# A change to a kernel

A Trainium2 kernel in raw Bass. Each change is traced through the code before it is run; then its result is given, and at the end why.

## The inputs

From the reference program:

~~~python
D_MODEL = 1024
BATCH = 1
SEQ = 256
DEPTH = 2
CHUNK = 64
Q_BLOCK = 128
MLA_HEADS = 8
MLA_NOPE = 64
MLA_ROPE = 32
MLA_V = 64
Q_LORA = 384
KV_LORA = 256
ROPE_THETA = 10000.0
SB_HEADS = 8
SB_DIM = 64
C_HEADS = 16
C_DIM = 64
LEFT_CHUNKS = 8
BAND = (LEFT_CHUNKS + 1) * CHUNK
REL_CLIP = 256
D_FF = -(-8 * D_MODEL // (3 * 256)) * 256
EVEN_IN = Q_LORA + KV_LORA + MLA_ROPE + 3 * SB_HEADS * SB_DIM
MIX_EVEN = MLA_HEADS * MLA_V + SB_HEADS * SB_DIM
MIX_ODD = C_HEADS * C_DIM
N_EVEN = (DEPTH + 1) // 2
N_ODD = DEPTH // 2
RMS_EPS = 1e-6
DEPTH_2 = 1
N_META = 16
D_CONV = D_MODEL
CONV_WIDTH = 31
N_HEADS = 8
HEAD_DIM = 128
N_KV_HEADS = 2
N_IDX_HEADS = 8
IDX_DIM = 64
TOPK_MAX = 256
D_FF_2 = 2816
FFN_CONV_WIDTH = 3
EPS = 1e-6
META_BONUS = 1e30
COLS = (
    2 * D_CONV,
    N_HEADS * HEAD_DIM,
    N_KV_HEADS * HEAD_DIM,
    N_KV_HEADS * HEAD_DIM,
    N_IDX_HEADS * IDX_DIM,
    IDX_DIM,
    N_IDX_HEADS,
    2 * D_MODEL,
)
D_IN_PROJ = sum(COLS)
def setup_inputs(seed=0):
    out = dict(first_inputs(seed))
    for name, value in second_inputs(seed + 1).items():
        if name != "x":
            out[name + "_2"] = value
    return out
def setup_inputs(seed=0):
    import zlib
    import numpy as np
    out = dict(_drawn_inputs(seed))
    spreads = {}
    factors = {'ev_g_cq': 5.797,
     'ev_g_ckv': 4.306,
     'od_rel_bias': 9.857,
     'conv_ln_g_2': 2.795,
     'conv_ln_b_2': 8.0,
     'conv_dw_b_2': 8.0,
     'ffn_dw_b_2': 8.0}
    for name, (base, spread) in spreads.items():
        noise = np.random.default_rng([zlib.crc32(name.encode()), seed]).standard_normal(out[name].shape)
        drawn = base * np.exp(spread * noise) if base else spread * noise
        out[name] = __import__('jax').numpy.asarray(drawn.astype(out[name].dtype))
    for name, factor in factors.items():
        out[name] = (out[name] * factor).astype(out[name].dtype)
    return out
~~~

## The kernel

This version passes the check below. Parts that the changes do not touch are left out, as marked.

~~~python
from contextlib import ExitStack
import numpy as np
import concourse.bass as bass
from concourse import mybir
F32 = mybir.dt.float32
F32R = mybir.dt.float32r
BF16 = mybir.dt.bfloat16
ACT = mybir.ActivationFunctionType
ALU = mybir.AluOpType
AX = mybir.AxisListType.X
P = 128
SEQ, D, META = 256, 1024, 16
T1, T2 = SEQ, SEQ + META
KT = D // P
DFF = 2816
FT = DFF // P
UC = 256
UNIT = KT * UC
RING, AHEAD, RAW = 4, 2, 4
EPS = 1e-6
MLA_H, NOPE, ROPE_D, VD = 8, 64, 32, 64
QL, KVL = 384, 256
SB_H, C_H, HD = 8, 16, 64
DH, KVH, IH, ID = 128, 2, 8, 64
TOPK = min(256, T2 // 4)
CONV_W, CHUNK = 31, 64
NEG, LOWEST, BONUS = -1e30, -3e38, 1e30
DOWN_KT = [(0, 6), (6, 6), (12, 5), (17, 5)]
# ... lines 29 to 35 left out
GAINS = {}
for _name, _rows in (("mix", 16), ("ffn", 16), ("final", 8), ("cq", 3), ("ckv", 2), ("mix2", 8),
                     ("ln_g", 8), ("ln_b", 8), ("dw_b", 8), ("ffn2", 8), ("final2", 8)):
    GAINS[_name] = (sum(r for _, r in GAINS.values()), _rows)
GAIN_ROWS = sum(r for _, r in GAINS.values())
def shape_constants():
# ... lines 42 to 48 left out
    def tables(dim, n):
        half = dim // 2
        inv = np.float32(10000.0) ** (-np.arange(0, dim, 2, dtype=np.float32) / np.float32(dim))
        ang = np.arange(n, dtype=np.float32)[:, None] * inv[None, :].astype(np.float32)
        rows = (np.arange(P) % dim) % half
# ... lines 54 to 64 left out
    where, at = {}, 0
    for name, a in parts.items():
        where[name] = (at, a.shape[1])
# ... lines 68 to 73 left out
class Phase:
    def __init__(self, plan, units, body, group=1, dmas=None, peel=0, pairs=4, widths=None, first=0):
        self.u0, self.units, self.body, self.group = plan["units"], units, body, group
        self.turns, self.rest = divmod(units, body)
        self.peel, self.pairs, self.first = peel, pairs, first
        self.groups = body // group
        self.used = list(plan["used"])
        self.dmas = dmas or [1] * units
        self.widths = widths or [UNIT] * units
        plan["units"] += units
        for n, d in enumerate(self.dmas):
            plan["loads"][(self.u0 + n) % RAW] += 16 * d
        for n in range(units // group):
            plan["used"][n % self.groups % pairs] += 1
        self.used_after = list(plan["used"])
        plan["phases"].append(self)
    def steps(self, eng):
        looped = self.turns - self.peel if self.turns - self.peel - self.first > 1 else 0
        for i in range(self.first if looped else 0):
            for k in range(self.body):
                yield i, k
        if looped:
            with eng.Fori(self.first, looped) as i:
                for k in range(self.body):
                    yield i, k
        for i in range(looped, self.turns):
            for k in range(self.body):
                yield i, k
        for k in range(self.rest):
            yield self.turns, k
    def unit(self, i, k):
        return i * self.body + (self.u0 + k)
    def pair(self, k):
        return k // self.group % self.groups % self.pairs
    def used_before(self, i, k):
        per_turn = max(1, self.groups // self.pairs)
        return i * per_turn + (self.used[self.pair(k)] + k // self.group % self.groups // self.pairs)
def build(nc, x, ev_w_in, ev_g_cq, ev_w_uq, ev_g_ckv, ev_w_ukv, ev_w_out, od_w_qkv, od_rel_bias,
# ... lines 112 to 114 left out
          final_norm_g_2, constants, where, out, debug=None):
    ctx = ExitStack()
    sems = {}
    def sem(name):
        if name not in sems:
            sems[name] = ctx.enter_context(nc.semaphore(name))
        return sems[name]
    def sb(name, shape, dt=F32, scope=None):
        return (scope or ctx).enter_context(nc.sbuf_tensor(name, shape, dt))
    raw = [sb(f"raw{s}", [P, UNIT]) for s in range(RAW)]
    w_hi = [sb(f"w_hi{s}", [P, UNIT], F32R) for s in range(RING)]
    w_lo = [sb(f"w_lo{s}", [P, UNIT], F32R) for s in range(RING)]
    h = sb("h", [P, KT, T2])
    u_hi = sb("u_hi", [P, KT, T2], F32R)
    u_lo = sb("u_lo", [P, KT, T2], F32R)
    work = sb("work", [P, KT, T2])
    const = sb("const", [P, constants.shape[1]])
    masks = sb("masks", [P, 4, P], BF16)
    gains = sb("gains", [P, GAIN_ROWS])
    ffn_dw = sb("ffn_dw", [P, 2, 2 * FT * 2])
    conv_w = sb("conv_w", [P, KT, CONV_W])
# ... lines 136 to 138 left out
    rstd_tok = sb("rstd_tok", [P, 2])
    def c(name):
        at, n = where[name]
        return const[:, at:at + n]
    ident, wide_ones = c("ident"), c("ones")
    ones = wide_ones[:, 0:P]
# ... lines 145 to 156 stand in the diff
            lat_lo = sb("lat_lo", [P, 5, T1], F32R, scope=t)
        p1 = sb("p1", [P, 2, 512], scope=s)
        pt1 = sb("pt1", [P, 2, 1024], scope=s)
        stat1 = sb("stat1", [P, 4, 4, 3], scope=s)
        k_rope = sb("k_rope", [P, T1], scope=s)
# ... lines 162 to 220 left out
    o1 = o3 = work[:].rearrange("p a b -> p (a b)")[:, 0:2 * D].rearrange("p (b d) -> p b d", b=2)
# ... lines 222 to 226 left out
    above, equal = dots(0), dots(1)
    def biased_ap(e, b):
        return biased[:, e % 2, chk.cols[b]:chk.cols[b] + (b + 1) * P]
    ps = ctx.enter_context(nc.psum_tensor("ps", [P, 8, 512], F32))
    def paired(t):
        return t.rearrange("p (j t) n -> p j t n", t=2)
# ... lines 233 to 239 stand in the diff
    ph_down0 = Phase(plan, 16, 8, group=4, widths=DOWN_WIDTHS)
    ph_qk = Phase(plan, 8, 4, first=1)
    ph_v = Phase(plan, 4, 4)
    ph_out1 = Phase(plan, 4, 4, pairs=3)
    ph_ffn1 = Phase(plan, 2 * DFF // UC, 4, first=1)
    ph_down1 = Phase(plan, 16, 8, group=4, widths=DOWN_WIDTHS)
    ph_conv = Phase(plan, 8, 8, pairs=2)
    ph_idx = Phase(plan, 3, 3, dmas=[3, 1, 1], widths=[KT * (2 * ID + IH), UNIT, UNIT], pairs=2)
    ph_proj = Phase(plan, 6, 6, pairs=2)
    ph_gate = Phase(plan, 5, 5, pairs=2)
    ph_gate_b = Phase(plan, 3, 3, pairs=1)
# ... lines 251 to 256 left out
    landed, widths, count = [], [], [0] * RAW
    for ph in plan["phases"]:
# ... lines 259 to 262 left out
    raw_landed = [sem(f"raw_landed{n}") for n in range(RAW)]
    hi_done, lo_done, unit_done = sem("hi_done"), sem("lo_done"), sem("unit_done")
# ... lines 265 to 272 left out
        turns = range(ph.turns - ph.peel)
        return i, t, max(widths[t + j * ph.body] for j in turns)
    def split_hi(ph, i, k):
        if (u := split_unit(ph, i, k)) is None:
            return
# ... lines 278 to 298 stand in the diff
    def norm_act(name, src, nk, cols, dim, split=None):
        n = cols.stop - cols.start
        for kt in range(nk):
            square(src(kt), kt, n)
        norm_finish_act(name, nk, cols, dim, split)
    def norm_finish_act(name, nk, cols, dim, split=None):
        one, at, _ = norm_at[name]
        n = cols.stop - cols.start
        nc.scalar.wait_ge(sem("ss_done"), one + 1)
        nc.scalar.activation(log_ms[:, 0:n], ps[:, 7, 0:n], ACT.Ln, scale=1.0 / dim,
# ... lines 309 to 314 left out
    def norm_round_act(at, nk, n, hi):
        for kt in range(nk):
            nc.scalar.wait_ge(sem("un_done"), at + kt + 1)
            nc.scalar.activation(hi(kt), work[:, kt, 0:n], ACT.Copy).then_inc(sem("xh_done"), 1)
    def norm_pe(name, nk, n):
        at = norm_at[name][2]
        for kt in range(nk):
            nc.tensor.wait_ge(sem("sq_done"), at + kt + 1)
            mm = nc.tensor.matmul(ps[:, 7, 0:n], ones, work[:, kt, 0:n], start=kt == 0,
                                  stop=kt == nk - 1)
        mm.then_inc(sem("ss_done"), 1)
# ... lines 326 to 330 left out
    def fold_squares(name, n):
        for j in (1, 2, 3) if name in LATE else (1, 2):
            nc.gpsimd.wait_ge(sem("sq_done"), norm_at[name][2] + 2 * j + 2)
            wait(nc.gpsimd, sem("sq_folded"), folded[name] + j - 1)
            first = paired(work)[:, 0, :, 0:n]
            nc.gpsimd.tensor_tensor(first, first, paired(work)[:, j, :, 0:n], ALU.add).then_inc(sem("sq_folded"), 1)
    def square_sums(name, n):
# ... lines 338 to 344 left out
        mm.then_inc(sem("ss_done"), 1)
# ... lines 346 to 349 left out
        mm.then_inc(sem("ss_done"), 1)
    def late_roots(name):
        one = norm_at[name][0]
        nc.scalar.wait_ge(sem("ss_done"), one + 1)
# ... lines 354 to 357 left out
    split_at = {}
    for name, nk in (("mix0", KT), ("cq", 3), ("ckv", 2), ("o0", KT), ("ffn0", KT), ("mix1", KT),
                     ("o1", KT), ("ffn1", KT), ("mix2", KT), ("o2", KT), ("ln", KT),
                     ("merge", KT), ("ffn2", KT)):
        split_at[name] = xl_total[0]
        xl_total[0] += nk
    def norm_dve(name, src, gain, nk, n, split=None, into=None, roots=None):
        one = norm_at[name][0]
        g0 = GAINS[gain[0]][0] + gain[1]
        def lo(kt):
            nc.vector.wait_ge(sem("xh_done"), split_at[name] + kt + 1)
            nc.vector.tensor_tensor(split[1](kt), work[:, kt, 0:n], split[0](kt).bitcast(F32),
                                    ALU.subtract).then_inc(sem("xl_done"), 1)
        nc.vector.wait_ge(sem("rstd_done"), one + 1)
        for kt in range(nk):
            dst = work[:, kt, 0:n] if into is None else into(kt)
            nc.vector.scalar_tensor_tensor(out=dst, in0=src(kt), scalar=gains[:, g0 + kt:g0 + kt + 1],
                                           in1=rstd[:, 0:n] if roots is None else roots, op0=ALU.mult,
                                           op1=ALU.mult)\
                .then_inc(sem("un_done"), 1)
            if split is not None and kt >= 1:
                lo(kt - 1)
        if split is not None:
            lo(nk - 1)
    def u_h(n):
        return lambda kt: u_hi[:, kt, 0:n]
    def u_l(n):
        return lambda kt: u_lo[:, kt, 0:n]
    C1, C2, CF = slice(META, T2), slice(0, T2), slice(META - 2, T2)
    NF = CF.stop - CF.start
    def h_at(cols):
        return lambda kt: h[:, kt, cols]
    def product(out_ap, pairs, start=True, stop=True):
        for n, (a_h, a_l, b_h, b_l) in enumerate(pairs):
            nc.tensor.matmul(out_ap, a_h, b_h, start=start and n == 0, stop=False)
            nc.tensor.matmul(out_ap, a_h, b_l, start=False, stop=False)
            mm = nc.tensor.matmul(out_ap, a_l, b_h, start=False, stop=stop and n == len(pairs) - 1)
        return mm
    def feature_tile(out_ap, s, nk, n, col, xh, xl, x0=0, start=True, stop=True):
        hi, lo = pw(w_hi[s], nk, n), pw(w_lo[s], nk, n)
        return product(out_ap, [(hi[:, kt, col:col + P], lo[:, kt, col:col + P], xh(x0 + kt), xl(x0 + kt))
                                for kt in range(nk)], start, stop)
    def token_tile(out_ap, s, nk, n, cols, xh, xl, x0=0):
        hi, lo = pw(w_hi[s], nk, n), pw(w_lo[s], nk, n)
        return product(out_ap, [(xh(x0 + kt), xl(x0 + kt), hi[:, kt, cols], lo[:, kt, cols])
                                for kt in range(nk)])
    def begin_unit(ph, i, k):
        s = (ph.u0 + k) % RING
        nc.tensor.wait_ge(lo_done, ph.unit(i, k) + 1)
# ... lines 407 to 409 left out
    def by_tokens(ph, i, k):
# ... lines 411 to 414 left out
        mm.then_inc(unit_done, 1)
    def two_tiles(ph, i, k, n, xh, xl, ready=None):
        s, p = begin_unit(ph, i, k)
        outs = [ps[:, 2 * p + t, 0:n] for t in range(2)]
        if ready is None:
            for t in range(2):
                mm = feature_tile(outs[t], s, KT, UC, t * P, xh, xl)
        else:
            hi, lo = pw(w_hi[s], KT, UC), pw(w_lo[s], KT, UC)
            for kt in range(KT):
                nc.tensor.wait_ge(sem("xl_done"), split_at[ready] + kt + 1)
                for t in range(2):
                    cols = slice(t * P, (t + 1) * P)
                    mm = product(outs[t], [(hi[:, kt, cols], lo[:, kt, cols], xh(kt), xl(kt))],
                                 kt == 0, kt == KT - 1)
        mm.then_inc(unit_done, 1)
    def down_unit(name, ph, i, k):
        s, p = begin_unit(ph, i, k)
        k0, nk = DOWN_KT[k % 4]
        if k < 4:
            nc.tensor.wait_ge(sem("ffn_lo"), 2 + FFN[name] + (k0 + nk + 1) // 2)
        for t in range(2):
# ... lines 437 to 442 stand in the diff
    class Attention:
        def __init__(self, name, heads, blocks, dv, banks, bufs, o, lag=1, pe_lag=None, out_lag=None, act_out=False):
            self.soft = {"mla": 0, "chunk": MLA_H, "dsa": MLA_H + C_H}.get(name)
            self.base, self.turns, self.blocks, self.dv, self.lag = ATT[name], heads // 4, blocks, dv, lag
            self.heads = heads
# ... lines 448 to 452 left out
            self.cols, at = [], 0
# ... lines 454 to 482 left out
        def S(self, e, b):
            _, nq, keys = self.blocks[b]
            return ps[0:nq, self.s_banks[e % len(self.s_banks)],
                      self.cols[b]:self.cols[b] + sum(n for _, n in keys)]
        def P(self, e, b, key=None):
            _, nq, keys = self.blocks[b]
            at = self.cols[b] + (0 if key is None else sum(n for _, n in keys[:key]))
            n = sum(n for _, n in keys) if key is None else keys[key][1]
            return self.p[0:nq, e % 2, at:at + n]
        def pt_ps(self, e, b, key):
            _, nq, keys = self.blocks[b]
            bank, at = self.tcols[b][key]
            return ps[0:keys[key][1], self.pt_banks[e % len(self.pt_banks)][bank], at:at + nq]
        def PT(self, e, b, key):
            _, nq, keys = self.blocks[b]
            bank, at = self.tcols[b][key]
# ... lines 499 to 556 left out
        def act(self, scale, src, between=None):
# ... lines 558 to 599 left out
        def dve(self, scale, src, before=None, between=None):
# ... lines 601 to 625 left out
    def pad_heads(att, q, q_dst, extra=None):
        for i, e in att.steps(nc.gpsimd):
# ... lines 628 to 630 left out
            rows = slice(64 * (e % 2), 64 * (e % 2) + 64)
# ... lines 632 to 641 left out
        _, nq, keys = att.blocks[b]
# ... lines 643 to 686 left out
    Q_ROPES = [(0, 4), (4, 8), (8, 10)]
# ... lines 688 to 694 left out
        for js, bank in turn_groups(n):
# ... lines 696 to 700 left out
    def turn_act(first, n, hi, skip=0):
        for js, bank in turn_groups(n):
            nc.scalar.wait_ge(sem("turned"), first + js[-1] + 1)
            nc.scalar.activation(tiles_ap(hi, js, n - skip), bank.rearrange("p (t n) -> p t n", n=n)[:, :, skip:],
                                 ACT.Copy).then_inc(sem("xh_done"), len(js))
    def turn_dve(name, n, hi, lo, skip=0):
        for js, bank in turn_groups(n):
            nc.vector.wait_ge(sem("xh_done"), split_at[name] + js[-1] + 1)
            nc.vector.tensor_tensor(tiles_ap(lo, js, n - skip), bank.rearrange("p (t n) -> p t n", n=n)[:, :, skip:],
                                    tiles_ap(hi, js, n - skip).bitcast(F32), ALU.subtract)\
                .then_inc(sem("xl_done"), len(js))
    def operands_ready(name, nk=KT):
        nc.tensor.wait_ge(sem("xl_done"), split_at[name] + nk)
    def residual_dve(ph, cols, group=1, late=None, roots=None):
# ... lines 715 to 738 left out
            .then_inc(sem("xh_done"), 1)
# ... lines 740 to 742 left out
        nc.vector.wait_ge(sem("xh_done"), j * 2 + (split_at[name] + t + 1))
        nc.vector.scalar_tensor_tensor(out=paired(u_lo)[:, j, t, 0:T1], in0=paired(h)[:, j, t, C1], scalar=gain,
                                       in1=paired(u_hi)[:, j, t, 0:T1].bitcast(F32), op0=ALU.mult, op1=ALU.subtract)\
            .then_inc(sem("xl_done"), 1)
# ... lines 747 to 751 left out
    def residual_act(ph, cols, group=1, late=None):
        n = cols.stop - cols.start
        before = 4 * [ph_out0, ph_down0, ph_out1, ph_down1, ph_merge, ph_down2].index(ph)
# ... lines 755 to 833 left out
    def column_units(w, per):
        def unit(i, k):
            if isinstance(i, int):
                return w[:, (i * per + k) * UC:(i * per + k + 1) * UC].rearrange("(k p) n -> p k n", p=P)
            whole = w.shape[1] // (per * UC)
            return w[:, 0:whole * per * UC].rearrange("(k p) (i m n) -> p k i m n", p=P, m=per, n=UC)[:, :, i, k, :]
        return unit
# ... lines 841 to 843 left out
    def begin_load(ph, i, k):
        wait(nc.sync, lo_done, ph.unit(i, k) - (RAW - 1))
        nc.sync.sem_inc(sem("slot_taken"), 1)
        s = (ph.u0 + k) % RAW
        return raw[s], raw_landed[s]
    def load(ph, i, k, src, nk=KT, n=UC):
        slot, landed_sem = begin_load(ph, i, k)
        nc.sync.dma_start(pw(slot, nk, n), src).then_inc(landed_sem, 16)
    def load_columns(ph, w):
        src = column_units(w, ph.body)
        for i, k in ph.steps(nc.sync):
            load(ph, i, k, src(i, k))
    def load_turns(ph, first, second):
        a, b = column_units(first, ph.body // 2), column_units(second, ph.body // 2)
        for i, k in ph.steps(nc.sync):
            load(ph, i, k, (a if k % 2 == 0 else b)(i, k // 2))
    def load_down(ph, w):
        src = down_units(w)
        for i, k in ph.steps(nc.sync):
            load(ph, i, k, src(i, k // 4, k % 4), nk=DOWN_KT[k % 4][1])
    block = ctx.enter_context(nc.Block())
    @block.sync
# ... lines 866 to 872 stand in the diff
                at, n = GAINS[name]
                nc.sync.dma_start(gain_rows[at:at + n, :], src.rearrange("a (r p) -> (a r) p", p=P)).then_inc(rows, 16)
            taps = ffn_dw_w_2[0]
            nc.sync.dma_start(dw_rows[:, 0, :], taps[0:2].rearrange("w (t p) -> (w t) p", p=P)).then_inc(rows, 16)
# ... lines 877 to 904 stand in the diff
            u = ev_w_uq[0].rearrange("(k p) (g a n) -> p k g a n", p=P, g=2, a=4)
            for kt in range(3):
                nc.sync.dma_start(v[:, kt, 0:256].rearrange("p (a n) -> p a n", a=4),
                                  u[:, kt, k, :, 0:NOPE]).then_inc(landed_sem, 16)
                nc.sync.dma_start(v[:, kt, 256:384].rearrange("p (a n) -> p a n", a=4),
                                  u[:, kt, k, :, NOPE:]).then_inc(landed_sem, 16)
        for k in range(2):
            slot, landed_sem = begin_load(ph_lat, 0, 2 + k)
            v = pw(slot, 2, 512)
            u = ev_w_ukv[0].rearrange("(k p) (a n) -> p k a n", p=P, a=MLA_H)
            for kt in range(2):
                nc.sync.dma_start(v[:, kt, :].rearrange("p (a n) -> p a n", a=MLA_H),
                                  u[:, kt, :, k * NOPE:(k + 1) * NOPE]).then_inc(landed_sem, 16)
# ... lines 918 to 927 left out
        slot, landed_sem = begin_load(ph_idx, 0, 0)
        v, u, at = pw(slot, KT, 2 * ID + IH), w.rearrange("(k p) n -> p k n", p=P), 2 * D + 8 * UC
        for r in range(2):
            nc.sync.dma_start(v[:, :, r * ID:(r + 1) * ID], u[:, :, at:at + ID]).then_inc(landed_sem, 16)
        nc.sync.dma_start(v[:, :, 2 * ID:], u[:, :, at + ID:at + ID + IH]).then_inc(landed_sem, 16)
# ... lines 933 to 943 left out
        for half in range(2):
            for t in range(2):
                cols = slice(half * 512, (half + 1) * 512)
                sp.wait_ge(sem(f"out_copied{t}"), half + 1)
                nc.sync.dma_start(out[0, t * P:(t + 1) * P, cols], out_rows[:, t, cols]).then_inc(sem("out_stored"), 16)
        sp.wait_ge(sem("out_stored"), 64)
    @block.gpsimd
    def _(pool):
        pool.wait_ge(sem("gains_ready"), 1)
# ... lines 953 to 958 left out
        def rope_part(i, e):
            if isinstance(i, int) and i == e == 0:
                pool.wait_ge(sem("rope_done"), 3)
            rows = slice(32 * e, 32 * e + 32)
# ... lines 963 to 982 left out
        for n in range(IH):
            e = n % 2
            rows = slice(64 * e, 64 * e + 64)
            wait(pool, sem("idx_pad"), n)
            wait(pool, sem("idx_scored"), n - 1)
            nc.gpsimd.tensor_copy(q_cur[rows, e, :], qi[rows, n // 2, :]).then_inc(sem("idx_pad"), 1)
# ... lines 989 to 993 left out
            wait(pool, sem("at_scores"), n + (dsa.base - 1))
            wait(pool, sem("pad_done"), n + dsa.base)
            nc.gpsimd.tensor_copy(q_cur[:, e % 2, :], q_d[:, n, :]).then_inc(sem("pad_done"), 1)
        fold_squares("ffn2", NF)
        fold_squares("final2", T1)
# ... lines 999 to 1006 stand in the diff
        act.wait_ge(sem("x_squared"), 1)
        act.wait_ge(sem("eps_ready"), 1)
# ... lines 1009 to 1016 stand in the diff
            p = ph_in.pair(k)
            act.wait_ge(unit_done, k + 1)
            src = pair_ap(p, T1)
            if k < 2:
                a = nc.scalar.activation(lat[:, 2 * k:2 * k + 2, :], src, ACT.Copy)
            elif k == 2:
                nc.scalar.activation(lat[:, 4, :], ps[:, 2 * p, 0:T1], ACT.Copy)
                a = nc.scalar.activation(k_rope[:], ps[:, 2 * p + 1, 0:T1], ACT.Copy)
# ... lines 1025 to 1033 left out
            cols = slice(0, T1)
# ... lines 1035 to 1040 left out
            elif k == 3:
                norm_finish_act("cq", 3, cols, QL, (lambda kt: lat_hi[:, kt, :],))
                act.wait_ge(sem("xl_done"), split_at["cq"] + 3)
# ... lines 1044 to 1047 left out
        for i, k in ph_lat.steps(act):
            split_hi(ph_lat, i, k)
            p = ph_lat.pair(k)
            act.wait_ge(unit_done, ph_lat.unit(i, k) + 1)
# ... lines 1052 to 1061 left out
        def softplus_log(n, e):
            b0 = n + (stk.base + 1)
            bank = ps[:, stk.s_banks[e], 0:stk.width]
# ... lines 1065 to 1087 left out
        residual_act(ph_out0, C1, late="ffn0")
        ffn_act("ffn0", ph_ffn0)
        act.preload_act_table_set("natural_log_exp_and_others")
        residual_act(ph_down0, C1, group=4, late="mix1")
# ... lines 1092 to 1105 left out
        residual_act(ph_out1, C1, late="ffn1")
        ffn_act("ffn1", ph_ffn1)
        act.preload_act_table_set("natural_log_exp_and_others")
        residual_act(ph_down1, C1, group=4)
        norm_finish_act("final", KT, C1, D)
        for kt in range(KT):
# ... lines 1112 to 1118 left out
            act.wait_ge(sem("xl_done"), split_at["mix2"] + KT)
# ... lines 1120 to 1191 left out
        nc.scalar.activation(log_ms[:, 0:NF], ps[:, 6, 0:NF], ACT.Ln, scale=1.0 / D, bias=eps[:]).then_inc(sem("ln_log"), 1)
        act.wait_ge(sem("ln_log"), 1)
        nc.scalar.activation(rstd[:, 0:NF], log_ms[:, 0:NF], ACT.Exp, scale=-0.5).then_inc(sem("ln_rstd"), 1)
        for kt in range(KT):
            act.wait_ge(sem("ln_scaled"), kt + 1)
            g, b = GAINS["ln_g"][0] + kt, GAINS["ln_b"][0] + kt
            nc.scalar.activation(work[:, kt, 0:NF], work[:, kt, 0:NF], ACT.Silu, scale=gains[:, g:g + 1],
                                 bias=gains[:, b:b + 1]).then_inc(sem("ln_silu"), 1)
        act.wait_ge(unit_done, ph_wo.unit(0, 3) + 1)
        for kt in range(KT):
            act.wait_ge(sem("ln_silu"), kt + 1)
            nc.scalar.activation(u_hi[:, kt, 0:NF], work[:, kt, 0:NF], ACT.Copy).then_inc(sem("xh_done"), 1)
        splits_act(ph_pw)
        act.wait_ge(unit_done, ph_pw.unit(0, 3) + 1)
        for j in range(4):
            act.wait_ge(sem("pw_added"), j + 1)
            nc.scalar.activation(paired(u_hi)[:, j, :, 0:NF], paired(work)[:, j, :, 0:NF], ACT.Copy).then_inc(sem("xh_done"), 2)
# ... lines 1209 to 1211 left out
        def f2_hi(j, s):
            act.wait_ge(sem("f2_mul"), j + 3)
            nc.scalar.activation(paired(a_hi)[:, j], act_a[:, s], ACT.Copy).then_inc(sem("ffn_hi"), 1)
        for i, k in ph_ffn2.steps(act):
# ... lines 1216 to 1219 left out
            act.wait_ge(unit_done, ph_ffn2.unit(i, k) + 1)
            act.wait_ge(sem("f2_mul"), j + 1)
            for t in range(2):
                tile = j * 2 + (t + (k % 2) * FT)
                dst = (cva if k % 2 == 0 else cvb)[:, s, t, :]
                a = nc.scalar.activation(dst, ps[:, 2 * p + t, 0:T1], ACT.Identity,
                                         scale=ffn_dw[:, 0, bass.ds(tile, 1)], bias=ffn_dw[:, 1, bass.ds(tile + 2 * FT, 1)])
            a.then_inc(sem("f2_tap0"), 1)
            if k % 2:
                first = ph_ffn2.pair(k - 1)
                act.wait_ge(pair_read[first], ph_ffn2.used_before(i, k - 1) + 1)
# ... lines 1231 to 1234 left out
        residual_act(ph_down2, C1, group=4)
        norm_finish_act("final2", KT, C1, D)
        for half in range(2):
            act.wait_ge(sem("out_turned"), half + 1)
            nc.scalar.activation(out_rows[:, 0, half * 512:(half + 1) * 512], ps[:, half, :], ACT.Copy)\
# ... lines 1240 to 1274 stand in the diff
                norm_pe("ckv", 2, T1)
        operands_ready("ckv", 2)
        lh, ll = (lambda kt: lat_hi[:, kt, :]), (lambda kt: lat_lo[:, kt, :])
        for i, k in ph_lat.steps(pe):
            s, p = begin_unit(ph_lat, i, k)
# ... lines 1280 to 1283 left out
            elif k == 2:
# ... lines 1285 to 1292 left out
            mm.then_inc(unit_done, 1)
            if k in (1, 2):
                wait(pe, pair_read[ph_lat.pair(k - 1)], ph_lat.used_before(0, k - 1) + 1)
            if k == 1:
                pe.wait_ge(sem("tables_landed"), 16)
                pairs_read(pe, ph_in)
                rope_pe(c("rot32"), rope_tiles[0:2], T1, 0, [4, 5])
            elif k == 2:
                rope_pe(c("rot32"), rope_tiles[2:], T1, 2, [4, 5])
        pairs_read(pe, ph_lat)
        pe.wait_ge(sem("consts_ready"), 1)
# ... lines 1304 to 1311 left out
        for i, k in ph_qk.steps(pe):
            if i == 0 and k == 3:
                pe.wait_ge(sem("tok_copied"), 1)
            two_tiles(ph_qk, i, k, T1, uh, ul, "mix1" if i == k == 0 else None)
            if i == k == 0:
                late_sums("mix1")
            if i == 0 and k == 1:
                pe.wait_ge(sem("rstd_done"), norm_at["mix1"][0] + 1)
# ... lines 1320 to 1334 left out
        uh, ul = u_h(T2), u_l(T2)
# ... lines 1336 to 1371 left out
        for i, k in ph_gate.steps(pe):
            two_tiles(ph_gate, i, k, NF, uh_f, ul_f)
            if k < len(Q_ROPES):
                pairs_read(pe, ph_proj)
                pe.wait_ge(sem("idx_relu"), IH)
                lo, hi = Q_ROPES[k]
# ... lines 1378 to 1400 left out
        def channel_sums(j):
            pe.wait_ge(sem("conv_tap"), 2 * (CONV_W - 1) * (j + 1))
# ... lines 1403 to 1424 left out
        for j in range(KT):
            pe.wait_ge(sem("un_done"), norm_at["final2"][1] + j + 1)
            for t in range(2):
                mm = nc.tensor.transpose(ps[:, 2 * t + j // 4, (j % 4) * P:(j % 4 + 1) * P],
                                         work[:, j, t * P:(t + 1) * P], ident)
# ... lines 1430 to 1432 left out
    def _(dve):
        links = [0]
        def link(ins):
            links[0] += 1
            ins.then_inc(sem("vector_link"), 1)
# ... lines 1438 to 1468 stand in the diff
            elif k == 4:
                norm_dve("ckv", lambda kt: lat[:, 3 + kt, :], ("ckv", 0), 2, T1,
                         (lambda kt: lat_hi[:, 3 + kt, :], lambda kt: lat_lo[:, 3 + kt, :]))
        for i, k in ph_lat.steps(dve):
            split_lo(ph_lat, i, k)
            if k == 1:
                dve.wait_ge(sem("tables_landed"), 16)
                rope_dve(rope_tiles[0:2], c("cos32"), c("sin32"), T1, 0, rope_t, [4, 5])
            elif k == 2:
                rope_dve(rope_tiles[2:], c("cos32"), c("sin32"), T1, 2, rope_t, [4, 5])
        mla.dve((NOPE + ROPE_D) ** -0.5, mla.S)
        def softplus_sums(n, e):
# ... lines 1481 to 1488 left out
            for b, (_, _, keys) in enumerate(BLOCKS1):
                lo, hi = stk.cols[b], stk.cols[b] + sum(m for _, m in keys)
# ... lines 1491 to 1496 left out
            nc.vector.tensor_tensor(st[:, 4, :], z, st[:, 3, :], ALU.subtract).then_inc(sem("st_t"), 1)
# ... lines 1498 to 1509 left out
        residual_dve(ph_out0, C1, late="ffn0")
        ffn_dve("ffn0", ph_ffn0)
        residual_dve(ph_down0, C1, group=4, late="mix1", roots=rstd[:, 0:T1])
        for i, k in ph_qk.steps(dve):
            split_lo(ph_qk, i, k)
            p = ph_qk.pair(k)
            dve.wait_ge(unit_done, ph_qk.unit(i, k) + 1)
# ... lines 1517 to 1535 left out
        residual_dve(ph_out1, C1, late="ffn1")
        ffn_dve("ffn1", ph_ffn1)
        residual_dve(ph_down1, C1, group=4, roots=rstd[:, 0:T1])
# ... lines 1539 to 1542 left out
        def conv(steps):
            for _ in range(steps):
# ... lines 1545 to 1551 left out
                for tile in (2 * j, 2 * j + 1):
                    src, tap = cin[:, tile, w + CF.start:w + CF.stop], conv_w[:, tile, w:w + 1]
# ... lines 1554 to 1577 left out
        def top_round(r):
            src = acc if r == 0 else left
# ... lines 1580 to 1606 left out
                    nc.vector.tensor_tensor(acc[:, lo:hi], acc[:, lo:hi], c("seen_mask"), ALU.add)
# ... lines 1608 to 1612 left out
        for i, k in ph_gate.steps(dve):
# ... lines 1614 to 1616 left out
            if k < len(Q_ROPES):
                lo, hi = Q_ROPES[k]
                rope_dve(q_tiles[lo:hi], c("cos128"), c("sin128"), T2, 8 + lo, rope4, [4, 5, 6, 7])
        last = (TOPK - 1) % 8
        for b, lo, hi in spans:
# ... lines 1622 to 1625 left out
        for b, lo, hi in spans:
# ... lines 1627 to 1630 left out
        for b, lo, hi in spans:
# ... lines 1632 to 1636 left out
        for lo, hi in ((META, 144), (288, 416)):
            a = nc.vector.tensor_tensor(left[:, lo:hi], left[:, lo:hi], c("seen_mask"), ALU.add)
# ... lines 1639 to 1667 left out
            dve.wait_ge(sem("xh_done"), split_at["ln"] + kt + 1)
            nc.vector.tensor_tensor(u_lo[:, kt, 0:NF], work[:, kt, 0:NF], u_hi[:, kt, 0:NF].bitcast(F32), ALU.subtract)\
                .then_inc(sem("xl_done"), 1)
        for kt in range(KT):
            ln_lo(kt)
        dve.wait_ge(sem("xl_done"), split_at["ln"] + KT)
# ... lines 1674 to 1684 left out
            dve.wait_ge(sem("xh_done"), split_at["merge"] + 2 * j + 2)
            nc.vector.tensor_tensor(paired(u_lo)[:, j, :, 0:NF], paired(work)[:, j, :, 0:NF], paired(u_hi)[:, j, :, 0:NF].bitcast(F32), ALU.subtract)\
                .then_inc(sem("xl_done"), 2)
# ... lines 1688 to 1713 left out
        residual_dve(ph_down2, C1, group=4)
        norm_dve("final2", h_at(C1), ("final2", 0), KT, T1)
        for half in range(2):
# ... lines 1717 to 1724 left out
def kernel(**inputs):
# ... lines 1726 to 1729 left out
    for name in _INS:
        a = np.ascontiguousarray(inputs[name])
        arrays[f"in_{name}"] = a
        args[name] = nc.dram_tensor(f"in_{name}", a.shape, mybir.dt.from_np(a.dtype), kind="ExternalInput").ap()
    constants, where = shape_constants()
    arrays["in_constants"] = constants
    args["constants"] = nc.dram_tensor("in_constants", constants.shape, F32, kind="ExternalInput").ap()
    args["out"] = nc.dram_tensor("out_0", (1, SEQ, D), F32, kind="ExternalOutput").ap()
    build(nc, where=where, **args)
    r = run_bass_kernel_spmd(nc, [arrays], core_ids=[0])
    return r.results[0]["out_0"]
~~~

## The check

Each version is built for the chip and then run in the instruction-level simulator with its race detector on. The run must end, and the outputs must be finite and agree with the reference within bounds. A version can fail by a data race, a semaphore race, a deadlock, NaN or inf, wrong values, a read of memory that it has not written, or a refusal by the build. The simulator fills memory that was never written with NaN and refuses most reads of bytes that still belong to an earlier tile.

## Change 1, to the kernel above

~~~diff
--- before.py
+++ after.py
@@ -145,12 +145,14 @@
     ident_b, chunk_b, before_b, seen_b = (masks[:, n, :] for n in range(4))
     with ExitStack() as s:
         x_rows = sb("x_rows", [P, 2, D], scope=s)
-        meta_rows = sb("meta_rows", [META, D], scope=s)
         x_stat = sb("x_stat", [P, 3, 2], scope=s)
         x_diag = sb("x_diag", [P, 2, P], scope=s)
+        sb("rows_place", [P, 10 * T1 - 2 * D - 6 - 2 * P], scope=s)
         gain_rows = sb("gain_rows", [GAIN_ROWS, P], scope=s)
         dw_rows = sb("dw_rows", [2 * 2 * FT, 2, P], scope=s)
+        sb("k_rope_place", [P, 3 * P + T1], scope=s)
         conv_rows = sb("conv_rows", [CONV_W, D], scope=s)
+        meta_rows = sb("meta_rows", [META, D], scope=s)
     with ExitStack() as s:
         with ExitStack() as t:
             lat_hi = sb("lat_hi", [P, 5, T1], F32R, scope=t)
@@ -233,7 +235,7 @@
     def pw(s, nk, n):
         return s[:, 0:nk * n].rearrange("p (k n) -> p k n", k=nk)
     plan = {"units": 0, "loads": [0] * RAW, "used": [0, 0, 0, 0], "phases": []}
-    ph_in = Phase(plan, 9, 9, dmas=[1, 1, 5, 1, 1, 1, 1, 1, 1], pairs=3)
+    ph_in = Phase(plan, 9, 9, dmas=[1, 1, 2, 1, 1, 1, 1, 1, 1], pairs=3)
     ph_lat = Phase(plan, 4, 4, dmas=[6, 6, 2, 2], widths=[3 * 384] * 2 + [2 * 512] * 2, pairs=2)
     ph_out0 = Phase(plan, 4, 4, pairs=3)
     ph_ffn0 = Phase(plan, 2 * DFF // UC, 4, first=1)
@@ -278,21 +280,37 @@
         turn, t, n = u
         nc.scalar.wait_ge(raw_landed[t % RAW], turn * (16 * ph.body // RAW) + landed[t])
         wait(nc.scalar, unit_done, turn * ph.body + (t - (RING - 1)))
+        if ph is ph_in and t == LATENT:
+            for to, of in latent_parts(w_hi[t], raw[t]):
+                a = nc.scalar.activation(to, of, ACT.Copy)
+            a.then_inc(hi_done, 1)
+            return
         nc.scalar.activation(w_hi[t % RING][:, 0:n], raw[t % RAW][:, 0:n], ACT.Copy).then_inc(hi_done, 1)
     def split_lo(ph, i, k):
         if (u := split_unit(ph, i, k)) is None:
             return
         turn, t, n = u
         nc.vector.wait_ge(hi_done, turn * ph.body + (t + 1))
+        if ph is ph_in and t == LATENT:
+            for (to, of), (hi, _) in zip(latent_parts(w_lo[t], raw[t]), latent_parts(w_hi[t], raw[t])):
+                a = nc.vector.tensor_tensor(to, of, hi.bitcast(F32), ALU.subtract)
+            a.then_inc(lo_done, 1)
+            return
         nc.vector.tensor_tensor(w_lo[t % RING][:, 0:n], raw[t % RAW][:, 0:n], w_hi[t % RING][:, 0:n].bitcast(F32),
                                 ALU.subtract).then_inc(lo_done, 1)
+    LATENT, HALF = 2, UNIT // 2
+    def latent_parts(to, of):
+        to, of = pw(to, KT, UC), pw(of, KT, UC)
+        return [(to[:, :, 0:P], of[:, :, 0:P]),
+                (to[:, :, P:UC].rearrange("p k (r n) -> p k r n", r=4),
+                 of[:, :, P:P + ROPE_D].unsqueeze(2).to_broadcast([P, KT, 4, ROPE_D]))]
     prologue = Phase({"units": -AHEAD, "loads": [0] * RAW, "used": [0] * 4, "phases": []}, AHEAD, AHEAD)
     norm_at, norm_n = {}, [0, 0, 0]
     for name, nk, nsq in (("mix0", KT, 0), ("cq", 3, 3), ("ckv", 2, 2), ("ffn0", KT, KT), ("mix1", KT, KT),
                           ("ffn1", KT, KT), ("final", KT, KT), ("mix2", KT, KT), ("ffn2", KT, KT), ("final2", KT, KT)):
         norm_at[name] = tuple(norm_n)
         norm_n[0] += 1
-        norm_n[1] += 0 if name in ("ffn0", "mix1", "ffn1") else nk
+        norm_n[1] += 0 if name in ("mix0", "ffn0", "mix1", "ffn1") else nk
         norm_n[2] += nsq
     def square(src, kt, n):
         nc.scalar.activation(work[:, kt, 0:n], src, ACT.Square).then_inc(sem("sq_done"), 1)
@@ -437,6 +455,8 @@
             mm = feature_tile(ps[:, 2 * p + t, 0:T1], s, nk, UC, t * P, lambda kt: a_hi[:, kt, :],
                               lambda kt: a_lo[:, kt, :], x0=k0, start=k % 4 == 0, stop=k % 4 == 3)
         mm.then_inc(unit_done, 1)
+    def half_bank(p):
+        return ps[:, p, :].rearrange("p (t n) -> p t n", t=2)
     def pair_ap(p, n):
         return ps[:, 2 * p:2 * p + 2, 0:n]
     ATT = {"mla": 0, "stick": MLA_H, "chunk": MLA_H + SB_H, "dsa": MLA_H + SB_H + C_H}
@@ -866,7 +886,7 @@
     def _(sp):
         def load_rows():
             rows = sem("rows_landed")
-            for name, src in (("mix", g_mix), ("ffn", g_ffn), ("final", g_final.unsqueeze(0)), ("cq", ev_g_cq),
+            for name, src in (("ffn", g_ffn), ("final", g_final.unsqueeze(0)), ("cq", ev_g_cq),
                               ("ckv", ev_g_ckv), ("mix2", mix_norm_g_2), ("ln_g", conv_ln_g_2),
                               ("ln_b", conv_ln_b_2), ("dw_b", conv_dw_b_2), ("ffn2", ffn_norm_g_2),
                               ("final2", final_norm_g_2.unsqueeze(0))):
@@ -877,28 +897,30 @@
             nc.sync.dma_start(dw_rows[0:2 * FT, 1, :], taps[2].rearrange("(t p) -> t p", p=P)).then_inc(rows, 16)
             nc.sync.dma_start(dw_rows[2 * FT:, 1, :], ffn_dw_b_2[0].rearrange("(t p) -> t p", p=P)).then_inc(rows, 16)
             nc.sync.dma_start(conv_rows[:], conv_dw_w_2[0]).then_inc(rows, 16)
-        early = where["rot32"][0]
-        nc.sync.dma_start(x_rows[:], x[0].rearrange("(b p) d -> p b d", p=P)).then_inc(sem("x_landed"), 16)
-        nc.sync.dma_start(const[:, 0:early], constants[:, 0:early]).then_inc(sem("x_landed"), 16)
-        nc.sync.dma_start(meta_rows[:], meta_tokens_2).then_inc(sem("x_landed"), 16)
+        early, idents = where["rot32"][0], P
+        nc.sync.dma_start(const[:, 0:idents], constants[:, 0:idents]).then_inc(sem("ident_landed"), 16)
+        nc.sync.dma_start(gain_rows[0:16, :], g_mix.rearrange("a (r p) -> (a r) p", p=P)).then_inc(sem("mix_landed"), 16)
+        for b in range(2):
+            nc.sync.dma_start(x_rows[:, b, :], x[0, b * P:(b + 1) * P, :]).then_inc(sem(f"x_landed{b}"), 16)
         w = ev_w_in[0]
         rope_col, b_col = QL + KVL, QL + KVL + ROPE_D
-        for k in range(9):
-            if k < 2:
-                load(ph_in, 0, k, column_units(w[:, 0:2 * UC], 9)(0, k))
-                if k == 0:
-                    load_rows()
-            elif k == 2:
-                slot, landed_sem = begin_load(ph_in, 0, k)
-                v, u = pw(slot, KT, UC), w.rearrange("(k p) n -> p k n", p=P)
-                nc.sync.dma_start(v[:, :, 0:P], u[:, :, 2 * UC:rope_col]).then_inc(landed_sem, 16)
-                for r in range(4):
-                    at = P + r * ROPE_D
-                    nc.sync.dma_start(v[:, :, at:at + ROPE_D], u[:, :, rope_col:b_col]).then_inc(landed_sem, 16)
-            else:
-                load(ph_in, 0, k, column_units(w[:, b_col:], 9)(0, k - 3))
-                if k == 4:
-                    nc.sync.dma_start(const[:, early:], constants[:, early:]).then_inc(sem("tables_landed"), 16)
+        slot, landed_sem = begin_load(ph_in, 0, 0)
+        first = column_units(w[:, 0:2 * UC], 9)(0, 0)
+        nc.sync.dma_start(pw(slot, KT, UC)[:, 0:KT // 2, :], first[:, 0:KT // 2, :]).then_inc(sem("half_landed"), 16)
+        nc.sync.dma_start(pw(slot, KT, UC)[:, KT // 2:, :], first[:, KT // 2:, :]).then_inc(landed_sem, 16)
+        load(ph_in, 0, 1, column_units(w[:, 0:2 * UC], 9)(0, 1))
+        slot, landed_sem = begin_load(ph_in, 0, LATENT)
+        v, u = pw(slot, KT, UC), w.rearrange("(k p) n -> p k n", p=P)
+        nc.sync.dma_start(v[:, :, 0:P], u[:, :, 2 * UC:rope_col]).then_inc(landed_sem, 16)
+        nc.sync.dma_start(v[:, :, P:P + ROPE_D], u[:, :, rope_col:b_col]).then_inc(landed_sem, 16)
+        for k in range(3, 9):
+            load(ph_in, 0, k, column_units(w[:, b_col:], 9)(0, k - 3))
+            if k == 3:
+                nc.sync.dma_start(meta_rows[:], meta_tokens_2).then_inc(sem("rows_landed"), 16)
+                load_rows()
+                nc.sync.dma_start(const[:, idents:early], constants[:, idents:early]).then_inc(sem("const_landed"), 16)
+            elif k == 4:
+                nc.sync.dma_start(const[:, early:], constants[:, early:]).then_inc(sem("tables_landed"), 16)
         for k in range(2):
             slot, landed_sem = begin_load(ph_lat, 0, k)
             v = pw(slot, 3, 384)
@@ -999,8 +1021,8 @@
     @block.scalar
     def _(act):
         act.preload_act_table_set("natural_log_exp_and_others")
-        act.wait_ge(sem("x_landed"), 48)
         for b in range(2):
+            act.wait_ge(sem(f"x_landed{b}"), 16)
             a = nc.scalar.activation(work[:].rearrange("p a b -> p (a b)")[:, b * D:(b + 1) * D], x_rows[:, b, :],
                                      ACT.Square, accum_out=x_stat[:, 0, b:b + 1])
         a.then_inc(sem("x_squared"), 1)
@@ -1009,8 +1031,19 @@
         nc.scalar.activation(x_stat[:, 1, :], x_stat[:, 0, :], ACT.Ln, scale=1.0 / D, bias=eps[:]).then_inc(sem("ln_done"), 1)
         act.wait_ge(sem("ln_done"), 1)
         nc.scalar.activation(x_stat[:, 2, :], x_stat[:, 1, :], ACT.Exp, scale=-0.5).then_inc(sem("rstd_done"), 1)
-        split_hi(prologue, 0, 0)
-        norm_round_act(0, KT, T1, u_h(T1))
+        def x_hi(kt):
+            act.wait_ge(sem("x_scaled"), kt + 1)
+            act.wait_ge(sem("mix_ready"), 1)
+            g = GAINS["mix"][0] + kt
+            nc.scalar.activation(u_hi[:, kt, 0:T1], ps[:, kt, 0:T1], ACT.Copy, scale=gains[:, g:g + 1]).then_inc(sem("xh_done"), 1)
+        act.wait_ge(sem("half_landed"), 16)
+        nc.scalar.activation(w_hi[0][:, 0:HALF], raw[0][:, 0:HALF], ACT.Copy).then_inc(sem("half_hi"), 1)
+        for kt in range(2):
+            x_hi(kt)
+        act.wait_ge(raw_landed[0], landed[0])
+        nc.scalar.activation(w_hi[0][:, HALF:], raw[0][:, HALF:], ACT.Copy).then_inc(hi_done, 1)
+        for kt in range(2, KT):
+            x_hi(kt)
         split_hi(prologue, 0, 1)
         for i, k in ph_in.steps(act):
             split_hi(ph_in, i, k)
@@ -1240,35 +1273,65 @@
                 .then_inc(sem("out_copied0"), 1)
     @block.tensor
     def _(pe):
-        pe.wait_ge(sem("x_landed"), 48)
-        for j in range(KT):
-            cols = slice(j * P, (j + 1) * P)
-            nc.tensor.transpose(ps[:, j, 0:META], meta_rows[:, cols], ident[0:META, 0:META])
+        pe.wait_ge(sem("ident_landed"), 16)
+        pe.wait_ge(sem("mix_landed"), 16)
+        nc.tensor.transpose(ps[:, 7, 0:16], gain_rows[0:16, :], ident[0:16, 0:16]).then_inc(sem("mix_turned"), 1)
+        pe.wait_ge(sem("diag_ready"), 1)
+        pe.wait_ge(sem("mix_ready"), 1)
+        for kt in range(KT):
             for b in range(2):
-                mm = nc.tensor.transpose(ps[:, j, META + b * P:META + (b + 1) * P], x_rows[:, b, cols], ident)
-            mm.then_inc(sem("x_turned"), 1)
-        pe.wait_ge(sem("rows_landed"), 16 * 15)
-        pe.wait_ge(sem("h_copied"), KT)
-        nc.tensor.transpose(ps[:, 0, 0:GAIN_ROWS], gain_rows[:], ident[0:GAIN_ROWS, 0:GAIN_ROWS])
-        for n in range(2):
+                mm = nc.tensor.matmul(ps[:, kt, b * P:(b + 1) * P], x_rows[:, b, kt * P:(kt + 1) * P], x_diag[:, b, :],
+                                      start=True, stop=True)
+            mm.then_inc(sem("x_scaled"), 1)
+        def h_turns(half):
+            if half:
+                pe.wait_ge(sem("h_copied"), 2)
+            for bank in (6, 7):
+                for t in range(2):
+                    j = 4 * half + 2 * (bank - 6) + t
+                    for b in range(2):
+                        mm = nc.tensor.transpose(ps[:, bank, t * T1 + b * P:t * T1 + (b + 1) * P],
+                                                 x_rows[:, b, j * P:(j + 1) * P], ident)
+                mm.then_inc(sem("h_turned"), 1)
+        def row_turns():
+            pe.wait_ge(sem("rows_landed"), 16 * 15)
+            pe.wait_ge(sem("h_copied"), 4)
+            nc.tensor.transpose(ps[:, 6, 0:GAIN_ROWS], gain_rows[:], ident[0:GAIN_ROWS, 0:GAIN_ROWS])
             rows = 4 * FT
-            nc.tensor.transpose(ps[:, 1 + n, 0:rows], dw_rows[:, n, :], ident[0:rows, 0:rows])
-        for j in range(KT):
-            mm = nc.tensor.transpose(ps[:, 3, j * CONV_W:(j + 1) * CONV_W], conv_rows[:, j * P:(j + 1) * P],
-                                     ident[0:CONV_W, 0:CONV_W])
-        mm.then_inc(sem("rows_turned"), 1)
-        pe.wait_ge(sem("diag_ready"), 1)
-        for b in range(2):
-            mm = nc.tensor.matmul(ps[:, 7, b * P:(b + 1) * P], ones, x_diag[:, b, :], start=True, stop=True)
-        mm.then_inc(sem("ss_done"), 1)
-        pe.wait_ge(sem("gains_ready"), 1)
+            for n in range(2):
+                nc.tensor.transpose(ps[:, 6, P + n * rows:P + (n + 1) * rows], dw_rows[:, n, :], ident[0:rows, 0:rows])
+            for j in range(KT):
+                nc.tensor.transpose(ps[:, 6, 3 * P + j * META:3 * P + (j + 1) * META], meta_rows[:, j * P:(j + 1) * P],
+                                    ident[0:META, 0:META])
+            for j in range(KT):
+                mm = nc.tensor.transpose(ps[:, 7, j * CONV_W:(j + 1) * CONV_W], conv_rows[:, j * P:(j + 1) * P],
+                                         ident[0:CONV_W, 0:CONV_W])
+            mm.then_inc(sem("rows_turned"), 1)
+            pe.sem_inc(sem("ss_done"), 1)
         uh, ul = u_h(T1), u_l(T1)
         for i, k in ph_in.steps(pe):
-            if k < 7:
-                two_tiles(ph_in, i, k, T1, uh, ul, "mix0" if k == 0 else None)
+            if k == 0:
+                pe.wait_ge(sem("half_lo"), 1)
+                pe.wait_ge(sem("xl_done"), 2)
+                hi, lo = pw(w_hi[0], KT, UC), pw(w_lo[0], KT, UC)
+                for kt in range(KT):
+                    if kt == KT // 2:
+                        pe.wait_ge(lo_done, 1)
+                    pe.wait_ge(sem("xl_done"), split_at["mix0"] + kt + 1)
+                    for t in range(2):
+                        cols = slice(t * P, (t + 1) * P)
+                        mm = product(ps[:, t, 0:T1], [(hi[:, kt, cols], lo[:, kt, cols], uh(kt), ul(kt))], kt == 0, kt == KT - 1)
+                mm.then_inc(unit_done, 1)
+            elif k < 7:
+                two_tiles(ph_in, i, k, T1, uh, ul)
             else:
                 by_tokens(ph_in, i, k)
+            if k < 2:
+                h_turns(k)
+            elif k == 2:
+                row_turns()
             if k == 3:
+                pe.wait_ge(sem("gains_ready"), 1)
                 norm_pe("cq", 3, T1)
             elif k == 4:
                 pe.wait_ge(sem("ln_done"), norm_at["cq"][0] + 1)
@@ -1438,31 +1501,55 @@
             dve.wait_ge(sem("vector_link"), links[0])
         dve.sem_inc(sem("ffn_lo"), 2)
         dve.sem_inc(sem("f2_mul"), 2)
-        dve.wait_ge(sem("x_landed"), 48)
         nc.vector.memset(eps[:], EPS).then_inc(sem("eps_ready"), 1)
-        for j in range(KT):
-            dve.wait_ge(sem("x_turned"), j + 1)
-            nc.vector.tensor_copy(h[:, j, :], ps[:, j, 0:T2]).then_inc(sem("h_copied"), 1)
+        dve.wait_ge(sem("mix_turned"), 1)
+        nc.vector.tensor_copy(gains[:, 0:16], ps[:, 7, 0:16]).then_inc(sem("mix_ready"), 1)
         dve.wait_ge(sem("rstd_done"), 1)
+        dve.wait_ge(sem("ident_landed"), 16)
         for b in range(2):
             a = nc.vector.tensor_scalar(x_diag[:, b, :], ident, x_stat[:, 2, b:b + 1], None, ALU.mult)
         a.then_inc(sem("diag_ready"), 1)
-        split_lo(prologue, 0, 0)
-        dve.wait_ge(sem("rows_turned"), 1)
-        nc.vector.tensor_copy(gains[:], ps[:, 0, 0:GAIN_ROWS])
-        nc.vector.tensor_copy(ffn_dw[:], ps[:, 1:3, 0:4 * FT])
-        nc.vector.tensor_copy(conv_w[:], ps[:, 3, 0:KT * CONV_W].rearrange("p (k w) -> p k w", w=CONV_W))\
-            .then_inc(sem("gains_ready"), 1)
-        dve.wait_ge(sem("gains_ready"), 1)
-        dve.wait_ge(sem("h_copied"), KT)
-        dve.wait_ge(sem("ss_done"), 1)
-        norm_dve("mix0", h_at(C1), ("mix", 0), KT, T1, (u_h(T1), u_l(T1)), roots=ps[:, 7, 0:T1])
-        for n, name in enumerate(("ident", "chunk_mask", "before_mask", "seen_mask")):
-            a = nc.vector.tensor_copy(masks[:, n, :], c(name))
-        a.then_inc(sem("consts_ready"), 1)
+        def x_lo(kt):
+            dve.wait_ge(sem("xh_done"), split_at["mix0"] + kt + 1)
+            dve.wait_ge(sem("mix_ready"), 1)
+            g = GAINS["mix"][0] + kt
+            nc.vector.scalar_tensor_tensor(out=u_lo[:, kt, 0:T1], in0=ps[:, kt, 0:T1], scalar=gains[:, g:g + 1],
+                                           in1=u_hi[:, kt, 0:T1].bitcast(F32), op0=ALU.mult, op1=ALU.subtract)\
+                .then_inc(sem("xl_done"), 1)
+        dve.wait_ge(sem("half_hi"), 1)
+        nc.vector.tensor_tensor(w_lo[0][:, 0:HALF], raw[0][:, 0:HALF], w_hi[0][:, 0:HALF].bitcast(F32), ALU.subtract)\
+            .then_inc(sem("half_lo"), 1)
+        for kt in range(2):
+            x_lo(kt)
+        dve.wait_ge(hi_done, 1)
+        nc.vector.tensor_tensor(w_lo[0][:, HALF:], raw[0][:, HALF:], w_hi[0][:, HALF:].bitcast(F32), ALU.subtract)\
+            .then_inc(lo_done, 1)
+        for kt in range(2, KT):
+            x_lo(kt)
         split_lo(prologue, 0, 1)
+        def h_copies(half):
+            for n in range(2):
+                dve.wait_ge(sem("h_turned"), 2 * half + n + 1)
+                j = 4 * half + 2 * n
+                nc.vector.tensor_copy(h[:, j:j + 2, C1], half_bank(6 + n)).then_inc(sem("h_copied"), 1)
+        def row_copies():
+            dve.wait_ge(sem("rows_turned"), 1)
+            nc.vector.tensor_copy(h[:, :, 0:META], ps[:, 6, 3 * P:4 * P].rearrange("p (k n) -> p k n", k=KT))
+            nc.vector.tensor_copy(gains[:, 16:], ps[:, 6, 16:GAIN_ROWS])
+            nc.vector.tensor_copy(ffn_dw[:], ps[:, 6, P:P + 8 * FT].rearrange("p (a b) -> p a b", a=2))
+            nc.vector.tensor_copy(conv_w[:], ps[:, 7, 0:KT * CONV_W].rearrange("p (k w) -> p k w", w=CONV_W))\
+                .then_inc(sem("gains_ready"), 1)
+            dve.wait_ge(sem("gains_ready"), 1)
+            dve.wait_ge(sem("const_landed"), 16)
+            for n, name in enumerate(("ident", "chunk_mask", "before_mask", "seen_mask")):
+                a = nc.vector.tensor_copy(masks[:, n, :], c(name))
+            a.then_inc(sem("consts_ready"), 1)
         for i, k in ph_in.steps(dve):
             split_lo(ph_in, i, k)
+            if k < 2:
+                h_copies(k)
+            elif k == 2:
+                row_copies()
             if k == 3:
                 norm_dve("cq", lambda kt: lat[:, kt, :], ("cq", 0), 3, T1,
                          (lambda kt: lat_hi[:, kt, :], lambda kt: lat_lo[:, kt, :]))
~~~

### Trace

1. Hunks in order.
 - Scratch: `meta_rows` moves last; two place-holders are added.
 - `ph_in`: unit 2 now has 2 DMAs.
 - `split_hi`/`split_lo`: unit 2 is split by `latent_parts`. `mix0` no longer counts in `un_done`.
 - `half_bank` gives a bank as two 256-column tiles.
 - Sync: `x_landed` becomes `ident_landed`, `x_landed0/1` and `const_landed`, with `meta_rows` moved to `rows_landed`; `mix_landed` is split off `rows_landed`. Unit 0 loads in halves.
 - ACT: `x_hi` reads banks 0 to 7.
 - PE: scaled products go to banks 0 to 7, with `h_turns` and `row_turns` in banks 6 and 7.
 - DVE: `x_lo`, `h_copies`, `row_copies`; the `consts_ready` work moves into `row_copies`.

2. Scratch in words. `x_rows` 0..2048, `x_stat` to 2054, `x_diag` to about 2310, `rows_place` (250) to about 2560. `gain_rows` to about 2688, `dw_rows` to about 2944, `k_rope_place` (640) to about 3584, `conv_rows` to about 4608, `meta_rows` to about 5632. In the later scope `lat_hi` and `lat_lo` take 0..2560. `k_rope` sits at 1024 + 2048 + 48 = 3120..3376. ACT writes `k_rope` after unit 2, possibly before `row_turns` reads the rows, but it falls in the place-holder. Where `lat` and the later outputs lie is left out.

3. DMA counts. The row loads drop `mix`, leaving 10 gains + 3 `dw_rows` + 1 `conv_rows`, and `meta_rows` makes 15. `16 * 15` agrees. Unit 2 issues two increments of 16, which `dmas` states. In unit 0, one half uses `half_landed` and the other uses `landed_sem`, so slot 0 still counts 16.

4. Unit 0 splitting. ACT waits `half_landed` for the low half and `raw_landed[0]` for the high half. DVE follows `half_hi`, then `hi_done` 1, and raises `half_lo`, then `lo_done` 1. PE takes kt 0..3 after `half_lo` and kt 4..7 after `lo_done` 1. Slot reuse waits on `lo_done`, which the in-order DVE raises after both halves. The split holds.

5. Latent unit. Does an unloaded column get read? `latent_parts` reads columns 0..127 and 128..159, the latter broadcast over 4 copies of 32. Both are loaded. The destinations fill 0..255, with shapes [P, 8, 4, 32] on both sides. `LATENT` is bound before any call. No unwritten byte is touched.

6. Banks at the start. The gain transpose uses bank 7; DVE copies it and raises `mix_ready`, and PE waits `mix_ready` before kt = 7 writes there. Each scaled bank holds two `start=True` products in disjoint columns and nothing accumulates afterwards, so cleared written-bits do no harm.
 Unit 0 overwrites banks 0 and 1. `xl_done` >= 2 covers both `x_lo` reads, and each of those follows its `x_hi` through `xh_done`. By kt = 7 PE has waited `xl_done` 8, so banks 2 to 7 are free too.

7. `h_turns(0)` fills banks 6 and 7 with tiles 0..3. The copies use j = 0 and 2. `h_turns(1)` waits `h_copied` 2 and writes tiles 4..7; the copies use j = 4 and 6. `row_turns` waits `h_copied` 4. Bank 6 then holds 0..93 (GAIN_ROWS = 93), 128..304 and 384..512; bank 7 holds 0..248. The copies read just those ranges. `ph_in` has pairs 0..2, banks 0..5, so there is no overlap. `norm_pe("cq")` writes bank 7 only after `gains_ready`, which the last copy raises. Order is kept.

8. Other counters. `pe.sem_inc(sem("ss_done"), 1)` replaces the first statistic; cq waits for 2, which needs its own matmul as well. `xh_done` and `xl_done` get 8 each. The `un_done` base drops by the 8 that `norm_dve` no longer adds. `rstd_done` still gets its first increment. No counter mismatch appears.

9. Constants. The old DMA `const[:, 0:early]` was one of the three that `x_landed` 48 covered, and PE waited for it before anything. The new one is cut: `const[:, 0:idents]`, with `idents` = 128, raises `ident_landed`; `const[:, idents:early]` raises `const_landed`. The 128-column first part is what `ident` needs. The parts' order is left out, but `ones` is a separate entry, and the old `ss_done` matmul read it having waited only for `0:early`. So `ones` lies in columns 128..early, and `const_landed` is what certifies it.
 Who reads `ones` first? The old diagonal product is gone. The next is `norm_pe("cq", 3, T1)` at k = 3: `nc.tensor.matmul(ps[:, 7, 0:n], ones, work[:, kt, 0:n], ...)`.

10. Is that read behind `const_landed`? PE's waits up to it include `ident_landed`, `mix_landed`, `rows_landed`, `lo_done` 4, `gains_ready` 1 and `sq_done`. Only DVE waits for `const_landed`, inside `row_copies`:
 `.then_inc(sem("gains_ready"), 1)`, `dve.wait_ge(sem("gains_ready"), 1)`, `dve.wait_ge(sem("const_landed"), 16)`.
 So `gains_ready` is raised before that wait, and PE's wait on it carries nothing about the constants.
 Does `lo_done` 4 carry it? DVE does `split_lo` for unit 3 at k = 1 (AHEAD = 2), before `row_copies` at k = 2. It does not. `consts_ready` would, but PE waits for it only after `ph_lat`.
 Does `sq_done` carry it? ACT's squares follow unit outputs and splits. The semaphore `const_landed` is new in this diff, so no unchanged hidden line can wait on it. A hidden ACT wait on `consts_ready` is not visible.

11. Can DMA issue order close it? Sync issues unit 3, `meta_rows`, the row loads, the constants, then unit 4. `rows_landed` concerns earlier DMAs only. ACT may have waited for unit 4 or 5 before squaring, and those are issued later on the same queue. But the Trainium skill's page "DMA: Bandwidth & Descriptors" says completion is not FIFO per issuing engine, and that a later k = 1 DMA's semaphore says nothing about an earlier k = 16 DMA's other 15 engines. Step 10 stands: the write of `ones` and PE's read have no ordering wait between them.

12. Remaining places. `row_copies` reads masks after `const_landed`; rope reads wait for `tables_landed`. `x_diag` reads `ident` after `ident_landed`. ACT's `x_hi` and DVE's `x_lo` read gains after `mix_ready`. These are ordered.

13. Weighing. Counts, shapes and banks agree wherever printed. The one open access is `norm_pe("cq")` reading `ones` out of `const[:, idents:early]` with no path from `const_landed`. In time the data probably arrives first, so values would likely be right, but the race detector looks for the missing order. The forecast is a data race on `const` between the sync DMA and the tensor engine. The doubt lies in hidden ACT lines and in how the detector treats one DMA queue.

Verdict before the run: it fails with a data race (chance of passing: 24 in 100).

### Result

The version passed the check.

## Why change 1 passed

A near version failed with a data race:

~~~text
RaceCondition: Single-core race (core 0)
WRITE(k_rope) without proper synchronization with prior op READ(gain_rows) which is PE instruction #178, but this WRITE is only synchronized with PE instructions through #177.
Prior Instruction I-3026 :  PE Matmult wait:S[h_copied]>=4 out=[dt.float32@ps_set+3072:[[4096, 128], [1, 93]]] in=[dt.float32@const_set:[[2768, 93], [1, 93]], dt.float32@gain_rows_set:[[128, 93], [1, 128]]] start_tensor_calc=True stop_tensor_calc=True is_transpose=True tile_size=(128, 128) tile_position=(0, 0) 
[cut]
~~~

From that version to this one:

~~~diff
--- before.py
+++ after.py
@@ -146,10 +146,12 @@
     with ExitStack() as s:
         x_rows = sb("x_rows", [P, 2, D], scope=s)
-        meta_rows = sb("meta_rows", [META, D], scope=s)
         x_stat = sb("x_stat", [P, 3, 2], scope=s)
         x_diag = sb("x_diag", [P, 2, P], scope=s)
+        sb("rows_place", [P, 10 * T1 - 2 * D - 6 - 2 * P], scope=s)
         gain_rows = sb("gain_rows", [GAIN_ROWS, P], scope=s)
         dw_rows = sb("dw_rows", [2 * 2 * FT, 2, P], scope=s)
+        sb("k_rope_place", [P, 3 * P + T1], scope=s)
         conv_rows = sb("conv_rows", [CONV_W, D], scope=s)
+        meta_rows = sb("meta_rows", [META, D], scope=s)
     with ExitStack() as s:
         with ExitStack() as t:
@@ -1330,4 +1332,5 @@
                 row_turns()
             if k == 3:
+                pe.wait_ge(sem("gains_ready"), 1)
                 norm_pe("cq", 3, T1)
             elif k == 4:
~~~

The easiest place to break is the write of `k_rope`. ACT makes it after `act.wait_ge(unit_done, k + 1)` at k = 2, but PE runs `row_turns()` after unit 2, so that wait does not cover the row transposes.

In the near version `meta_rows` took words 2048 to 3072, which puts `x_diag` at about 3078..3334 and `gain_rows` at about 3334..3462. `k_rope` is 3120..3376 and overlaps `gain_rows`. The message fits exactly: the write is synchronized only through PE #177, and the transpose of `gain_rows` is #178.

Here `rows_place` starts `gain_rows` at about 2560. `sb("k_rope_place", [P, 3 * P + T1], scope=s)` occupies about 2944..3584, so `k_rope` meets no row buffer. The rule comes from the message and the code's allocations: a write by one engine to bytes that another engine has read needs an ordering wait.

The added `pe.wait_ge(sem("gains_ready"), 1)` keeps `norm_pe` from writing bank 7 before DVE copies `conv_w` out of it. No shown run isolates that wait.

For `ones`, a likely explanation is that the checker accepts queue order. At k = 2 ACT waits for unit 4, queued on sync behind `const[:, idents:early]`; DVE's `split_lo` waits for `hi_done` 5 before `row_copies` raises `gains_ready`; PE waits for `gains_ready` before it reads `ones`. No shown run tests how the checker treats queue order, so this is unconfirmed.

The trace in hindsight. Steps 10, 11 and 13 led to the wrong forecast. Step 10 says the write of `ones` and PE's read have no path; step 11 then applies the page "DMA: Bandwidth & Descriptors" to dismiss queue order, and step 13 assumes that the race detector judges by the same rule. That was never checked.

The printed code offered the route: `split_hi` at ACT's k = 2 waits for unit 4's `raw_landed`, and sync issues that load after the constants. DVE's `split_lo` at k = 2 waits for that unit's `hi_done` before `row_copies`, so `gains_ready` carries it to PE. Step 10 looked only at unit 3's split at k = 1, and its claim that the wait on `gains_ready` carries nothing about the constants misses this link to a later load on the same queue. The simulator accepted the access; the skill page says that a later k = 1 DMA's semaphore says nothing about an earlier k = 16 DMA's other 15 engines, and also that each engine's increment lands only after every earlier write from that SDMA engine. By the page the passing version therefore has no such gap here: `const[:, idents:early]` and unit 4's load both have 128 partitions, so both use all 16 engines (not run on a chip).

Step 2 correctly found `k_rope` inside its place-holder, and step 7 correctly closed bank 7, but step 13 did not rank either as the main risk.

To carry over. When scratch scopes reuse addresses and reads move later on an engine, compute the word ranges and match each new owner's write to the last old read its semaphore really covers. When a DMA is split under a new semaphore, read the skill's rule that one queue does not complete in order with its condition: a later DMA on fewer engines says nothing about the earlier one's other engines.
